# A change to a kernel

A Trainium2 kernel in raw Bass. Each change is traced through the code before it is run; then its result is given, and at the end why.

## The inputs

From the reference program:

~~~python
D_MODEL = 1024
BATCH = 1
SEQ = 256
DEPTH = 2
N_EVEN = (DEPTH + 1) // 2
N_ODD = DEPTH // 2
D_A = D_MODEL // 2
D_B = D_MODEL // 2
CONV_A = 31
CONV_B = 3
D_IN_EVEN = 2 * D_A + 3 * D_B
D_RNN = D_MODEL
RNN_BLOCK = 256
RNN_HEADS = D_RNN // RNN_BLOCK
CONV_C = 4
LRU_C = 8.0
N_EXPERTS = 16
N_EXPERT_GROUPS = 4
EXPERTS_PER_GROUP = N_EXPERTS // N_EXPERT_GROUPS
TOP_K = 2
D_EXPERT = D_MODEL
MOE_BLOCK = 128
LN_EPS = 1e-5
ALPHA = (2.0 * DEPTH) ** 0.25
BETA = (8.0 * DEPTH) ** -0.25
HEAD_DIM = 64
A_HEADS = 4
IDX_HEADS = 8
IDX_DIM = 64
DSA_TOPK_MAX = 256
DSA_IDX_SCALE = (IDX_HEADS ** -0.5) * (IDX_DIM ** -0.5)
B_HEADS = 4
MOBA_BLOCK = 256
MOBA_TOPK = 3
MOBA_Q_CHUNK = 64
C_HEADS = 8
Q_BLOCK = 128
D_FF = 2816
ROPE_THETA = 10000.0
RMS_EPS = 1e-6
A_WIDTH = A_HEADS * HEAD_DIM
B_WIDTH = B_HEADS * HEAD_DIM
C_WIDTH = C_HEADS * HEAD_DIM
MIX_WIDTH = A_WIDTH + B_WIDTH + C_WIDTH
IN_WIDTH = sum(IN_SIZES)
_drawn_inputs = setup_inputs
def setup_inputs(seed=0):
    out = dict(first_inputs(seed))
    for name, value in second_inputs(seed + 1).items():
        if name != "x":
            out[name + "_2"] = value
    return out
def setup_inputs(seed=0):
    import zlib
    import numpy as np
    out = dict(_drawn_inputs(seed))
    spreads = {}
    factors = {'even_a_ln_g': 2.682,
     'even_a_ln_b': 2.754,
     'odd_b_gate_a': 7.209,
     'odd_b_gate_x': 6.414,
     'a_q_norm_2': 6.952,
     'a_k_norm_2': 7.623,
     'b_q_norm_2': 7.714,
     'b_k_norm_2': 7.604,
     'c_q_norm_2': 6.119,
     'c_k_norm_2': 6.311}
    for name, (base, spread) in spreads.items():
        noise = np.random.default_rng([zlib.crc32(name.encode()), seed]).standard_normal(out[name].shape)
        drawn = base * np.exp(spread * noise) if base else spread * noise
        out[name] = __import__('jax').numpy.asarray(drawn.astype(out[name].dtype))
    for name, factor in factors.items():
        out[name] = (out[name] * factor).astype(out[name].dtype)
    return out
~~~

## The kernel

This version passes the check below. Parts that the changes do not touch are left out, as marked.

~~~python
from contextlib import ExitStack
import concourse.bass as bass
from concourse import mybir
ALU = mybir.AluOpType
ACT = mybir.ActivationFunctionType
AX = mybir.AxisListType.X
F32 = mybir.dt.float32
F32R = mybir.dt.float32r
I32 = mybir.dt.int32
P = 128
SEQ = 256
TB = SEQ // P
D = 1024
KC = D // P
SLOT = 2048
RAW_SLOTS = 6
SPLIT_SLOTS = 3
AHEAD = 3
DEPTH = 2
ALPHA = (2.0 * DEPTH) ** 0.25
# ... lines 21 to 23 left out
CONV_A = 31
CONV_B = 3
# ... lines 26 to 34 left out
NE = 16
NG = 4
EPG = NE // NG
CAP = 64
ROUNDS = SEQ // CAP
MOE_ROWS = 4
# ... lines 41 to 46 stand in the diff
MOE_RAW_AT = MOE_OWN_AT + MOE_OWN
MOE_XT_AT = MOE_RAW_AT + RAW_SLOTS // 2
MOE_SLOTS = MOE_XT_AT + 1
D_FF = 2816
FF_COLS = 256
FF_GROUPS = D_FF // FF_COLS
FF_CHUNKS = 3 * FF_GROUPS
X_LAYERS = 5
HD = 64
IN_WIDTH = 3792
IN_COLS = 474
# ... lines 58 to 74 left out
OUT_CHUNKS = KC // 2
# ... lines 76 to 78 left out
C_ODD_OUT = C_ODD_IN + 2 * (2 * D // 512)
C_LAYERS = C_ODD_OUT + OUT_CHUNKS
C_FFN1 = 0
C_MIX_IN = C_FFN1 + FF_CHUNKS
C_MIX_OUT = C_MIX_IN + 2 * IN_GROUPS
C_FFN2 = C_MIX_OUT + KC
# ... lines 85 to 99 left out
class N:
    def __init__(self, base, *terms):
        self.base = base + sum(r * k for r, k in terms if isinstance(r, int))
        self.terms = tuple((r, k) for r, k in terms if not isinstance(r, int))
    def __add__(self, n):
        return N(self.base + n, *self.terms)
    def __sub__(self, n):
        return self + (-n)
    def times(self, m):
        return N(self.base * m, *[(r, k * m) for r, k in self.terms])
    def plus(self, reg, k):
        if isinstance(reg, int):
            return self + reg * k
        return N(self.base, *self.terms, (reg, k))
    @property
    def v(self):
        out = self.base
        for r, k in self.terms:
            out = r * k + out
        return out
# ... lines 120 to 125 left out
def build_program(nc, A, out):
    ctx = ExitStack()
    with ctx:
        base = (nc.sbuf_base + 63) // 64 * 64
        place = [base]
# ... lines 131 to 138 left out
        def sem(name):
            return ctx.enter_context(nc.semaphore(name))
        raw_base = place[0]
        raw = [at(f"raw{i}", [P, SLOT]) for i in range(RAW_SLOTS)]
        split_base = place[0]
        w_hi = [at(f"w_hi{i}", [P, SLOT], F32R) for i in range(SPLIT_SLOTS)]
        w_lo = [at(f"w_lo{i}", [P, SLOT], F32R) for i in range(SPLIT_SLOTS)]
        x = at("x", [P, TB, D])
        xt_base = place[0]
        xT_both = at("xT_both", [P, KC, 2, SEQ], F32R)
        xT_hi, xT_lo = xT_both[:, :, 0], xT_both[:, :, 1]
        ident = at("ident", [P, P])
# ... lines 151 to 167 left out
        onec = at("onec", [P, 1])
        stats = at("stats", [P, TB, 2, 6])
        mv = at("mv", [P, TB, 2])
        std = at("std", [P, TB])
        squares = at("squares", [P, 4])
        rstd = at("rstd", [P, TB])
# ... lines 174 to 179 left out
        count_i = at("count_i", [P, 1], I32)
        region = place[0]
        xp = nc.alloc_sbuf_tensor_at("xp", [P, TB, D], F32, offset=region)
        lng = at("lng", [P, D])
        lnb = at("lnb", [P, D])
        region1 = place[0]
        place[0] = region1
# ... lines 187 to 198 left out
        place[0] = region1
        u_rec = at("u_rec", [P, 2, TB, 512])
        place[0] = region1
# ... lines 202 to 206 left out
        place[0] = at_conv
        lru_r = at("lru_r", [P, KC, SEQ])
        place[0] = after_conv
# ... lines 210 to 213 left out
        place[0] = (nc.sbuf_usable_end - 2 * SLOT * 4) // 32 * 32
        gate_w = [at(f"gate_w{i}", [P, SLOT]) for i in range(2)]
        place[0] = region
        yT = nc.alloc_sbuf_tensor_at("yT", [P, KC, SEQ], F32, offset=region)
        u_gate = at("u_gate", [P, 2, TB, 512])
        place[0] = region1
# ... lines 220 to 225 left out
        heT = at("heT", [P, KC, CAP])
        gated = Y = hid
        raw_xT = nc.alloc_sbuf_tensor_at("raw_xT", [P, KC, SEQ], F32, offset=xt_base)
# ... lines 229 to 234 stand in the diff
        gscore = at("gscore", [P, TB, NG])
        grank = at("grank", [P, TB, NG])
# ... lines 237 to 248 left out
        place[0] = region
# ... lines 250 to 260 left out
        place[0] = region
# ... lines 262 to 264 left out
        QK = at("QK", [P, TB, 2560])
# ... lines 266 to 275 left out
        place[0] = after_qkt
# ... lines 277 to 279 left out
        place[0] = after_qkt
        place[0] = after_mix
# ... lines 282 to 295 left out
        acc = ctx.enter_context(nc.psum_tensor("acc", [P, 4, 512], F32))
        W = ctx.enter_context(nc.psum_tensor("W", [P, 4, 512], F32))
        landed = [sem(f"landed{i}") for i in range(RAW_SLOTS)]
        hi_ready = sem("hi_ready")
        lo_ready = sem("lo_ready")
        used = sem("used")
# ... lines 302 to 304 left out
        ident_ok = sem("ident_ok")
        vec_ps = sem("vec_ps")
        vecs_ok = sem("vecs_ok")
        wr_ok = sem("wr_ok")
        xt_ps, xt_hi_s, xt_lo_s = sem("xt_ps"), sem("xt_hi_s"), sem("xt_lo_s")
        tm_act = sem("tm_act")
        vec_in = sem("vec_in")
        ln_in = sem("ln_in")
        ln_mv, ln_std, ln_rs = sem("ln_mv"), sem("ln_std"), sem("ln_rs")
        ln_acc0, ln_raw, ln_turned, ln_copied = sem("ln_acc0"), sem("ln_raw"), sem("ln_turned"), sem("ln_copied")
        ln_x0 = sem("ln_x0")
        x_ready = sem("x_ready")
        ev = {n: sem("ev_" + n) for n in ("pad", "a", "bx", "tp", "tr", "product", "summed", "conv", "back", "mv", "std", "an", "an_ps", "silu", "done")}
        od = {n: sem("od_" + n) for n in ("pad", "tp", "tr", "xc", "gates_in", "gates", "ri", "nla", "exp", "m2", "sqrt", "done", "sp", "sp2")}
# ... lines 319 to 324 stand in the diff
        mx = {n: sem("mx_" + n) for n in ("in", "sq", "ss", "std", "copied", "blank", "qkp", "qkd", "dup", "qkt", "qkta", "is", "relu",
                                          "bias", "wide", "decay", "decay_sb", "z", "ln", "s", "sb", "p", "t", "te", "o", "at", "cg", "ib")}
        ov = [{n: sem(f"ov{i}_" + n) for n in ("landed", "free", "tensor", "scalar", "vector")} for i in range(DEPTH)]
        stored = sem("stored")
        block = ctx.enter_context(nc.Block())
        def slot_of(c):
            return c.base % RAW_SLOTS
        def split_slot(c):
            return c.base % SPLIT_SLOTS
        def landed_count(c):
            return N(16 * (c.base // RAW_SLOTS + 1), *[(r, 16 * (k // RAW_SLOTS)) for r, k in c.terms])
        def moe_count(layer, m):
            slot = m % MOE_SLOTS
            a_layer = len(range(slot, MOE_LAYER, MOE_SLOTS))
            return 16 * (layer * a_layer + m // MOE_SLOTS + 1)
        def raw_freed(layer, i):
            return ring_freed(layer, MOE_RAW_AT + i // 2)
        def ring_freed(layer, slot):
            return MOE_LAYER * layer + MOE_LAYER - 1 - (MOE_LAYER - 1 - slot) % MOE_SLOTS + 1
# ... lines 344 to 346 left out
        def ov_done(o, step, k):
            engine = next(n for n, steps in OV_STEPS.items() if step in steps)
# ... lines 349 to 356 stand in the diff
            l, i = divmod(call.base - 4, 4)
            return 8 + 20 * l + (0, 4, 12, 16)[i]
        def root_count(call):
            l, i = divmod(call.base, 3)
# ... lines 361 to 378 left out
        def rotate(eng, src_at, dst_at, heads, scratch, between=None):
            w = heads * HD
            src = proj[:, :, src_at:src_at + w].rearrange("p b (h d) -> p b h d", d=HD)
            dst = QK[:, :, dst_at:dst_at + w].rearrange("p b (h d) -> p b h d", d=HD)
# ... lines 383 to 394 left out
        def _(sp):
            def load(c, src, shape, after_moe=None):
# ... lines 397 to 401 left out
                dst = raw[slot_of(c)][:, 0:k * n].rearrange("p (k n) -> p k n", k=k)
# ... lines 403 to 405 left out
            def projection(c0, w, groups, n, first=0, after_moe=None, order=range(KC), whole=0):
                for j in range(first, groups):
                    for half in range(2):
                        i = 2 * j + half
                        if RAW_SLOTS <= i < RAW_SLOTS + whole:
                            sp.wait_ge(used, (c0 + (i - RAW_SLOTS + 1)).v)
# ... lines 412 to 416 left out
            def out_pairs(c0, w, order):
                for i in range(OUT_CHUNKS):
                    load(c0 + i, rows(w, order[2 * i] * P, 2, 0, D), (2, D))
            def fetch(layer, m):
                e, i, q = m // MOE_CHUNKS, m % MOE_CHUNKS // MOE_Q, m % MOE_Q
# ... lines 422 to 428 stand in the diff
                first, second, third = sorted(range(MOE_RAW_AT, MOE_XT_AT), key=last_split)
                sp.wait_ge(lo_ready, last_split(first))
                fetch(layer, first)
                if layer == 0:
                    sp.wait_ge(lo_ready, last_split(second))
                    fetch(layer, second)
                sp.wait_ge(*last_own_free)
                fetch(layer, MOE_RAW_AT - 1)
                if layer:
                    sp.wait_ge(lo_ready, last_split(second))
# ... lines 439 to 441 left out
                sp.wait_ge(*region_free)
# ... lines 443 to 465 left out
            def ffn(c0, l, which):
# ... lines 467 to 469 left out
                def up(w, c, j):
                    src = w[:, bass.ds(j * FF_COLS, FF_COLS)].rearrange("(k p) n -> p k n", p=P)
# ... lines 472 to 475 left out
                def down(c, j):
                    src = wd[bass.ds(j * FF_COLS, FF_COLS), :].rearrange("(k p) n -> p k n", p=P)
# ... lines 478 to 533 left out
        def _(pool):
# ... lines 535 to 543 left out
            for i, names in enumerate(VEC_SETS):
                r = 0
                for name, n in names:
# ... lines 547 to 549 left out
                    src = flat.rearrange("(r c) -> r c", c=P)
# ... lines 551 to 574 left out
            def layer_norm(layer):
                pool.wait_ge(me["ga"], NE * (layer + 1))
                load_ln(2 * layer)
                pool.wait_ge(x_ready, 2 * layer + 2)
                load_ln(2 * layer + 1)
            pool.wait_ge(tm_act, 4)
            g.tensor_tensor(u_even[:, :, 1536:2048], u_even[:, :, 1536:2048], u_even[:, :, 2048:2560],
# ... lines 582 to 591 stand in the diff
                    src = A[name][bass.ds(l, 1)].rearrange("a d -> (a d)").partition_broadcast(P)
                    pool.dma_start(head_gain[:, i, :], src).then_inc(mx["in"], 16)
                for i, name in enumerate(("c_q_norm_2", "c_k_norm_2")):
                    for r in range(2):
                        pool.dma_start(c_gain[r * HD:(r + 1) * HD, i:i + 1], A[name][bass.ds(l, 1)].rearrange("a d -> d a")).then_inc(mx["in"], 16)
                src = A["forget_bias_2"][bass.ds(l, 1)].rearrange("a d -> (a d)").partition_broadcast(P)
                pool.dma_start(fb[:], src).then_inc(mx["in"], 16)
# ... lines 599 to 610 left out
        def _(act):
            s = nc.scalar
            def split(c, cols=SLOT, after_moe=None):
                if after_moe is not None:
                    act.wait_ge(moe_used, MOE_LAYER * (after_moe + 1))
                act.wait_ge(landed[slot_of(c)], landed_count(c).v)
                if c.terms or c.base >= SPLIT_SLOTS:
                    act.wait_ge(used, (c - (SPLIT_SLOTS - 1)).v)
                s.activation(w_hi[split_slot(c)][:, 0:cols], raw[slot_of(c)][:, 0:cols], ACT.Copy).then_inc(hi_ready, 1)
# ... lines 620 to 631 left out
            def layer_norm_router(layer):
# ... lines 633 to 637 left out
                                     W[:, 2 * b + h, :].rearrange("p (k t) -> p k t", k=4), ACT.Copy).then_inc(ln_copied, 1)
                act.drain()
                act.wait_ge(ln_mv, 3 * layer + 1)
# ... lines 641 to 646 stand in the diff
            def upper(q, src):
                s.activation(xT_hi[:, 2 * q:2 * q + 2, :], src.rearrange("p (a t) -> p a t", a=2), ACT.Copy).then_inc(xt_hi_s, 1)
# ... lines 649 to 654 left out
            act.sem_inc(hi_ready, 1)
# ... lines 656 to 667 left out
            def channels(i):
                act.wait_ge(ev["tp"], i + 1)
                for kk in range(2):
                    c = 2 * i + kk
                    dst = (aT[:, c % 4, CONV_A - 1:], bxT[:, c % 4, CONV_B - 1:], bbT[:, c % 4, :])[c // 4]
# ... lines 673 to 765 left out
            def more_rounds(layer):
                o = ov[layer]
                with act.Fori(0, ROUNDS - 1) as r:
                    with act.Fori(0, NE) as e:
                        k = N(0, (r, NE), (e, 1))
                        act.wait_ge(*ov_done(o, "gathered", k))
                        s.activation(xe[0][:, :, 0:CAP], W[:, 3, :].rearrange("p (k t) -> p k t", t=CAP), ACT.Copy).then_inc(o["scalar"], 1)
# ... lines 773 to 777 left out
                        s.activation(gated[:], W[:, 0, :], ACT.Silu).then_inc(o["scalar"], 1)
                        act.wait_ge(o["free"], (k.times(24) + (3 * KC + 1)).v)
                        s.activation(Y[:], W[:, 2, :], ACT.Copy, scale=gslot[:]).then_inc(o["scalar"], 1)
            def whole_copies(b):
                for h in range(2):
                    act.wait_ge(xt_ps, turned_already(N(2)) + 2 * b + h + 1)
# ... lines 784 to 789 stand in the diff
            whole_copies(0)
            split(N(C_ODD_IN + 2))
# ... lines 792 to 794 left out
            for q in range(4):
                s.activation(xT_hi[:, 2 * q:2 * q + 2, :], whole_xT[:, 2 * q:2 * q + 2, :], ACT.Copy).then_inc(xt_hi_s, 1)
            act.wait_ge(od["pad"], 1)
            def columns(j):
                act.wait_ge(used, C_ODD_IN + 2 * j + 2)
                for b in range(TB):
                    dst = (u_rec, u_gate)[j // 2][:, j % 2, b, :]
# ... lines 802 to 848 left out
            gelu(2)
            gelu(3)
# ... lines 851 to 867 stand in the diff
                act.wait_ge(rm["row"], (at0 + 1).v)
                s.activation(root_row[:], acc[:, 0, 0:SEQ], ACT.Copy).then_inc(rm["row_in"], 1)
            def mean_squares(call):
                act.wait_ge(x_ready, (call + X_LAYERS).v)
# ... lines 872 to 874 left out
                s.activation(std[:], squares[:, 0:TB], ACT.Sqrt, bias=rmeps[:]).then_inc(rm["std"], 1)
# ... lines 876 to 878 left out
            def ffn(c0, g0, last):
                def silu(f, n):
# ... lines 881 to 887 stand in the diff
                    for t in range(2):
                        c = (c0 + (2 + 3 * t)).plus(i, 6)
# ... lines 890 to 902 left out
            def mixer(l, c0):
# ... lines 904 to 912 left out
                def evict(j, last=False):
# ... lines 914 to 916 left out
                    for b in range(TB):
                        done = s.activation(proj[:, b, IN_COLS * j:IN_COLS * (j + 1)], W[:, (2 * j + b) % 4, 0:IN_COLS],
# ... lines 919 to 1008 left out
                for k in range(2, KC - 1):
                    split(c0 + (C_MIX_OUT + k + AHEAD), D if k + AHEAD < KC else SLOT)
            for l in range(DEPTH):
                c0 = N(C_LAYERS).plus(l, LAYER_CHUNKS)
                if l == 0:
                    block_root(1, 1)
# ... lines 1015 to 1020 stand in the diff
                    turned(N(5, (l, 4)), gain_of("mix_norm_2", l), b)
                split(c0 + (C_FFN1 + FF_CHUNKS - 1 + AHEAD))
                mean_squares(N(1, (l, 3)))
                mixer(l, c0)
# ... lines 1025 to 1030 stand in the diff
                    root_table()
                    for k in range(AHEAD - 1):
                        split(c0 + (LAYER_CHUNKS + k))
        @block.vector
        def _(dve):
            v = nc.vector
            def rest(c, cols=SLOT):
                dve.wait_ge(hi_ready, (c + 1).v)
                v.tensor_tensor(w_lo[split_slot(c)][:, 0:cols], raw[slot_of(c)][:, 0:cols],
                                w_hi[split_slot(c)][:, 0:cols].bitcast(F32), ALU.subtract).then_inc(lo_ready, 1)
# ... lines 1041 to 1055 left out
            def layer_norm_router(layer, count):
# ... lines 1057 to 1067 left out
                v.drain().then_inc(ln_mv, 1)
                dve.wait_ge(ln_std, 3 * layer + 1)
                v.reciprocal(rstd[:], std[:])
                v.drain()
                v.scalar_tensor_tensor(nmr[:], mv[:, :, 0], -1.0, rstd[:], ALU.mult, ALU.mult)
                v.drain().then_inc(ln_rs, 1)
                wide = [P, TB, NE]
                v.tensor_tensor(router_fix[:], router_sums[:, 0, layer].unsqueeze(1).to_broadcast(wide), nmr[:].unsqueeze(2).to_broadcast(wide), ALU.mult)
# ... lines 1076 to 1101 stand in the diff
            v.memset(onec[:], 1.0)
            v.memset(aT[:, :, 0:CONV_A - 1], 0.0)
            v.memset(bxT[:, :, 0:CONV_B - 1], 0.0)
            v.drain().then_inc(ev["pad"], 1)
            dve.wait_ge(x_in, 16)
            dve.sem_inc(x_ready, 1)
            def lower(q, src, count):
                dve.wait_ge(xt_hi_s, count)
                v.tensor_tensor(xT_lo[:, 2 * q:2 * q + 2, :], src.rearrange("p (a t) -> p a t", a=2), xT_hi[:, 2 * q:2 * q + 2, :].bitcast(F32),
                                ALU.subtract).then_inc(xt_lo_s, 1)
            lower(2, W[:, 2, :], 1)
            lower(3, W[:, 3, :], 2)
            dve.sem_inc(lo_ready, 1)
# ... lines 1115 to 1118 left out
            def convolve(first, last_tap):
                for k in range(first, last_tap):
                    for c in range(4 if k >= CONV_A_PE else 2):
                        tap = vec("even_a_dw", 4 * k + c)
                        src = aT[:, c, k:k + SEQ]
# ... lines 1124 to 1154 left out
            for k in range(CONV_B):
                for c in range(4):
                    tap = vec("even_b_dw", 4 * k + c)
                    src = bxT[:, c, k:k + SEQ]
# ... lines 1159 to 1168 left out
            v.tensor_tensor(xT_lo[:, 4:8, :], cb[:], xT_hi[:, 4:8, :].bitcast(F32), ALU.subtract).then_inc(ev["done"], 1)
# ... lines 1170 to 1191 left out
            v.tensor_tensor(xT_lo[:, 0:4, :], a2[:], xT_hi[:, 0:4, :].bitcast(F32), ALU.subtract).then_inc(ev["done"], 1)
# ... lines 1193 to 1226 left out
            def experts(layer):
                i = layer
                dve.wait_ge(rt["logits"], i + 1)
                wide = [P, TB, NE]
# ... lines 1231 to 1256 left out
                v.scalar_tensor_tensor(pos[:, :, 0:NE], W[:, 1, 0:TB * NE].rearrange("p (b e) -> p b e", b=TB), 1.0, top2[:],
                                       ALU.add, ALU.mult)
                v.tensor_reduce(count_max[:], W[:, 1, TB * NE:(TB + 1) * NE], AX, ALU.max)
                v.drain()
                v.tensor_scalar(pos[:, :, 0:NE], pos[:, :, 0:NE], -1.0, None, ALU.add)
# ... lines 1262 to 1267 stand in the diff
                    v.drain()
                    for b in range(TB):
                        v.scalar_tensor_tensor(x[:, b, :], x[:, b, :], rstd[:, b:b + 1], lnb[:], ALU.mult, ALU.add)
                    v.drain().then_inc(x_ready, 1)
                def pick_tokens(e):
                    for b in range(TB):
                        last = v.tensor_scalar(pick[e % 4][:, b, :], slot_ids[:, 0, :], pos[:, b, e:e + 1], None, ALU.is_equal)
                    last.then_inc(me["pick"], 1)
# ... lines 1276 to 1295 left out
            def more_rounds(layer):
                o = ov[layer]
                dve.wait_ge(me["sc"], NE * (layer + 1))
                with dve.Fori(0, ROUNDS - 1) as r:
                    with dve.Fori(0, NE) as e:
# ... lines 1301 to 1309 left out
                        dve.wait_ge(*ov_done(o, "hidden_turned", k))
                        v.tensor_copy(heT[:].rearrange("p (h k) t -> p k h t", h=2),
# ... lines 1312 to 1319 stand in the diff
            rest(N(C_ODD_IN + 2))
            for q in range(4):
                dve.wait_ge(xt_hi_s, turned_already(N(2)) + q + 1)
                own = slice(2 * q, 2 * q + 2)
                v.tensor_tensor(xT_lo[:, own, :], whole_xT[:, own, :], xT_hi[:, own, :].bitcast(F32), ALU.subtract).then_inc(xt_lo_s, 1)
            def convolve(h):
                for k in range(CONV_C):
                    for c in range(4 * h, 4 * h + 4):
                        tap = vec("odd_c_dw", 8 * k + c)
                        src = xrT[:, c, k:k + SEQ]
# ... lines 1330 to 1341 left out
                v.tensor_tensor(xT_lo[:, own], xc[:, own], xT_hi[:, own].bitcast(F32), ALU.subtract).then_inc(od["done"], 1)
# ... lines 1343 to 1378 left out
            halves_of(4, 2)
            halves_of(6, 2)
# ... lines 1381 to 1389 stand in the diff
                v.scalar_tensor_tensor(x[:, 0, :], sums[:, 0:2, :].rearrange("p a n -> p (a n)"), scale, x[:, 0, :], ALU.mult, ALU.add)
                v.drain().then_inc(rm["x0"], 1)
            def add_second(count, sums=acc):
                scale = half_root[:, 1:2] if sums is acc else 1.0
                dve.wait_ge(used, count.v)
                v.scalar_tensor_tensor(x[:, 1, 0:512], sums[:, 2, :], scale, x[:, 1, 0:512], ALU.mult, ALU.add)
                v.drain().then_inc(rm["x1a"], 1)
                v.scalar_tensor_tensor(x[:, 1, 512:], sums[:, 3, :], scale, x[:, 1, 512:], ALU.mult, ALU.add)
                v.drain().then_inc(x_ready, 1)
            def reciprocal_root(count, blocks):
                dve.wait_ge(rm["std"], count)
                v.reciprocal(rstd[:, blocks], std[:, blocks])
                v.drain().then_inc(rm["rs"], 1)
            def inverse_roots(call):
                dve.wait_ge(rm["std"], root_count(call) + 1)
# ... lines 1405 to 1408 left out
                last.then_inc(rm["xd"], 1)
                v.tensor_scalar(half_root[:], rstd[:], 0.5, None, ALU.mult)
            def turned_x(call, gain):
                scaled(N(4 + 4 * (call.base // 3) + (0, 1, 3)[call.base % 3]), gain)
            def gain_of(name, l):
# ... lines 1414 to 1423 stand in the diff
                def up_sums(f, sm, n):
                    dve.wait_ge(sm, n.v)
                    v.tensor_reduce(up_sum[:, f, :], W[:, 2 * f + 1, :].rearrange("p (h t) -> p t h", h=2), AX, ALU.add)
                    v.drain().then_inc(ff["h"], 1)
                def hidden(parity, f, n):
                    dve.wait_ge(ff["sg"], (n + (f + 1)).v)
                    v.tensor_tensor(hb[:, f, :], up_sum[:, f, :], sg[:, f, :], ALU.mult)
                    v.drain()
                    hi, lo = hT_hi[:, parity, f, :], hT_lo[:, parity, f, :]
                    v.tensor_copy(hi, hb[:, f, :])
                    v.drain()
# ... lines 1435 to 1445 stand in the diff
                group(0, g0, c0, c0 + 3, g0.base // (2 * FF_GROUPS) + 1)
                rest(c0 + 4)
# ... lines 1448 to 1459 left out
            def mixer(l, c0):
# ... lines 1461 to 1469 left out
                def normalise(r, between=None):
# ... lines 1471 to 1475 left out
                    for b in range(TB):
                        heads = proj[:, b, at0:at0 + n * HD]
                        dst = heads if r < 2 else QK[:, b, 1536:2560]
# ... lines 1479 to 1515 left out
                def finish(u):
# ... lines 1517 to 1520 left out
                    for r in range(2):
                        dst = attn[:, b, 256 * grp:256 * (grp + 1)].rearrange("p (a r d) -> p r a d", r=2, d=HD)[:, r]
# ... lines 1523 to 1603 left out
                for u in range(8):
# ... lines 1605 to 1615 left out
                    if u == 7:
                        rest(c0 + (C_MIX_OUT + AHEAD), D)
                    finish(u)
                attention_rests((3,))
                for k in range(1, KC - 2):
                    rest(c0 + (C_MIX_OUT + k + AHEAD), D if k + AHEAD < KC else SLOT)
# ... lines 1622 to 1630 stand in the diff
                ffn(c0 + C_FFN1, N(0, (l, 4 * FF_GROUPS)), False)
                add_first(N(1, (l, 3)))
                turned(N(5, (l, 4)), gain_of("mix_norm_2", l), 0)
# ... lines 1634 to 1652 left out
        def _(pe):
# ... lines 1654 to 1667 left out
            def wait_block(call, b, kc):
                if kc % 2 == 0:
                    pe.wait_ge(xt_lo_s, turned_already(call) + 4 * b + kc // 2 + 1)
            def idle_products(n, bank):
                for _ in range(n):
                    t.matmul(bank.rearrange("p (a k) -> p a k", a=4), zeros[:], zeros[:].unsqueeze(1).to_broadcast([P, 4, P]),
                             start=True, stop=True)
# ... lines 1675 to 1678 left out
            def half_group(c0, j, half, n, turned=None):
# ... lines 1680 to 1683 left out
                hi, lo = w_hi[split_slot(c)], w_lo[split_slot(c)]
# ... lines 1685 to 1691 left out
            def into_acc(c, kn, a_hi, a_lo, first, final, ends=None, midway=None, sums=acc):
                pe.wait_ge(lo_ready, (c + 1).v)
                hi, lo = w_hi[split_slot(c)], w_lo[split_slot(c)]
                steps = [(k, b) for b in range(TB) for k in range(kn)] if final else [(k, b) for k in range(kn) for b in range(TB)]
                for k, b in steps:
                    tok = slice(b * P, (b + 1) * P)
                    st, sp_ = first and k == 0, final and k == kn - 1
                    for n in range(2):
                        cols = slice(k * D + 512 * n, k * D + 512 * (n + 1))
                        t.matmul(sums[:, 2 * b + n, :], a_hi(k)[:, tok], hi[:, cols], start=st, stop=False)
                        t.matmul(sums[:, 2 * b + n, :], a_hi(k)[:, tok], lo[:, cols], start=False, stop=False)
                    for n in range(2):
                        cols = slice(k * D + 512 * n, k * D + 512 * (n + 1))
# ... lines 1705 to 1840 left out
            def experts(layer):
# ... lines 1842 to 1863 left out
                idle_products(6, W[:, 0, :])
                pe.wait_ge(me["pick"], NE * layer + 2)
                pe.wait_ge(me["xp"], layer + 1)
# ... lines 1867 to 1880 stand in the diff
                    tokens = xe[e // 2 % 2][:, :, CAP * (e % 2):CAP * (e % 2 + 1)]
                    for q in range(MOE_Q):
                        pe.wait_ge(me["xe"], NE * layer + 2 * (e // 2) + q + 1)
# ... lines 1884 to 1889 stand in the diff
                        pair = e // 2 + 1
                        pe.wait_ge(me["pick"], NE * layer + 2 * pair + 2)
                        pe.wait_ge(me["xe"], NE * layer + e + 2)
                        gather_pair(pair, e % 2, 3)
# ... lines 1894 to 1904 stand in the diff
                pe.sem_inc(o["free"], 1)
                with pe.Fori(0, ROUNDS - 1) as r:
                    with pe.Fori(0, NE) as e:
                        k = N(0, (r, NE), (e, 1))
                        def row(i, bank, stationary, kc):
# ... lines 1910 to 1952 left out
            def gate_products(h):
                pe.wait_ge(od["xc"], h // 2 + 1)
                for jc in range(2):
# ... lines 1956 to 1958 left out
                    for part in range(2):
                        for ic in range(2):
                            cols = slice((2 * h + ic) * 256 + jc * P, (2 * h + ic) * 256 + (jc + 1) * P)
# ... lines 1962 to 1990 left out
            for i, ready in enumerate((1, 1, 2, 3)):
# ... lines 1992 to 1995 left out
                pe.wait_ge(od["done"], ready)
                into_acc(N(C_ODD_OUT + i), 2, lambda k: xT_hi[:, 2 * i + k, :], lambda k: xT_lo[:, 2 * i + k, :], i == 0, i == OUT_CHUNKS - 1,
# ... lines 1998 to 2003 stand in the diff
                        if first:
                            wait_block(call, 0, kc)
                        cols = slice(kc * FF_COLS + f * P, kc * FF_COLS + (f + 1) * P)
                        wide, narrow = W[:, bank, :], W[:, bank, 0:SEQ]
                        if kc < KC - 1:
                            t.matmul(wide, hi[:, cols], xT_both[:, kc].rearrange("p h t -> p (h t)"), start=(kc == 0), stop=False)
                            t.matmul(narrow, lo[:, cols], xT_hi[:, kc, :], start=False, stop=False)
                        else:
                            t.matmul(narrow, lo[:, cols], xT_hi[:, kc, :], start=False, stop=False)
# ... lines 2013 to 2019 stand in the diff
                            pe.wait_ge(ff["h"], (n + (f + 1 - 2)).v)
                        if f == 0:
                            pe.wait_ge(lo_ready, (c + (i + 1)).v)
                        columns(c + i, f, 2 * f + i, first and f == 0 and i == 0).then_inc(used if f else ff["first"], 1)
                def down(c, parity, n, first, final, midway=None):
                    pe.wait_ge(ff["hT"], n.v)
                    into_acc(c, 2, lambda k: hT_hi[:, parity, k, :], lambda k: hT_lo[:, parity, k, :], first, final, rm["acc0"] if final else None, midway)
                def root_products():
                    pe.wait_ge(rm["xd"], norm_count)
                    for b in range(TB):
                        last = t.matmul(acc[:, 0, b * P:(b + 1) * P], tri[:, P:2 * P], inv_root[:, b, :], start=True, stop=True)
                    last.then_inc(rm["row"], 1)
                after = {4: 0, 7: 2, 8: 3, 11: 5}[call.base]
                if after_mixer(call):
# ... lines 2034 to 2041 stand in the diff
                def group(c, j_par, n, first):
                    up(c, n)
                    down(c + 2, j_par, n, first, False)
# ... lines 2045 to 2050 left out
            def mixer(l, c0):
# ... lines 2052 to 2054 left out
                def first_half(half, b):
                    pe.wait_ge(lo_ready, (c + half + 1).v)
                    hi, lo = w_hi[split_slot(c + half)], w_lo[split_slot(c + half)]
# ... lines 2058 to 2215 left out
def kernel(**inputs):
# ... lines 2217 to 2222 left out
    for name, a in {**inputs, "rope_cos": cos, "rope_sin": sin}.items():
        a = np.ascontiguousarray(a)
        arrays[f"in_{name}"] = a
        A[name] = nc.dram_tensor(f"in_{name}", a.shape, mybir.dt.from_np(a.dtype), kind="ExternalInput").ap()
# ... lines 2227 to 2230 left out
~~~

## The check

Each version is built for the chip and then run in the instruction-level simulator with its race detector on. The run must end, and the outputs must be finite and agree with the reference within bounds. A version can fail by a data race, a semaphore race, a deadlock, NaN or inf, wrong values, a read of memory that it has not written, or a refusal by the build. The simulator fills memory that was never written with NaN and refuses most reads of bytes that still belong to an earlier tile.

## Change 1, to the kernel above

~~~diff
--- before.py
+++ after.py
@@ -41,6 +41,7 @@
 MOE_Q = KC // MOE_ROWS
 MOE_CHUNKS = 3 * MOE_Q
 MOE_LAYER = NE * MOE_CHUNKS
+MOE_BY_ROW = 3
 MOE_OWN = 3
 MOE_SPLIT_AT = 0
 MOE_OWN_AT = MOE_SPLIT_AT + SPLIT_SLOTS
@@ -229,6 +230,7 @@
         prob = at("prob", [P, TB, NE])
         rmax = at("rmax", [P, TB])
         rsum = at("rsum", [P, TB])
+        alpha_ident = nc.alloc_sbuf_tensor_at("alpha_ident", [P, P], F32, offset=place[0])
         cmp = at("cmp", [P, TB * NG, 4, 8])
         rank = at("rank", [P, TB, NE])
         top2 = at("top2", [P, TB, NE])
@@ -319,6 +321,7 @@
         rt = {n: sem("rt_" + n) for n in ("sums", "logits", "max", "exp", "chosen", "ranks", "ready")}
         me = {n: sem("me_" + n) for n in ("xp", "pick", "ga", "xe", "pt", "pte", "sg", "h", "tr", "hT", "y", "sc")}
         moe_landed = [sem(f"moe_landed{i}") for i in range(MOE_SLOTS)]
+        moe_last = [[sem(f"moe_last{i}_{k}") for k in range(MOE_ROWS - 1)] for i in range(MOE_BY_ROW)]
         moe_used = sem("moe_used")
         rm = {n: sem("rm_" + n) for n in ("std", "rs", "xd", "acc0", "x0", "x1a", "row", "row_in")}
         ff = {n: sem("ff_" + n) for n in ("first", "gate", "sg", "h", "hT")}
@@ -349,8 +352,10 @@
             steps = OV_STEPS[engine]
             return o[engine], (k.times(len(steps)) + (steps.index(step) + 1)).v
         def crowded(eng, layer):
+            return eng.If(largest(eng, layer) > CAP)
+        def largest(eng, layer):
             eng.wait_ge(rt["ready"], layer + 1)
-            return eng.If(eng.value_load(count_i[0:1, 0:1], min_val=0, max_val=SEQ) > CAP)
+            return eng.value_load(count_i[0:1, 0:1], min_val=0, max_val=SEQ)
         def turned_already(call):
             if call.base < 4:
                 return 2 * call.base
@@ -422,7 +427,11 @@
                 slot = m % MOE_SLOTS
                 dst = moe_ring[slot][:].rearrange("p (k n) -> p k n", k=MOE_ROWS)
                 src = A[("moe_w1", "moe_w3", "moe_w2")[i]][layer, e, MOE_ROWS * P * q:MOE_ROWS * P * (q + 1), :].rearrange("(p k) n -> p k n", k=MOE_ROWS)
-                sp.dma_start(dst, src).then_inc(moe_landed[slot], 16)
+                if m >= MOE_LAYER - MOE_BY_ROW:
+                    for k in range(MOE_ROWS):
+                        sp.dma_start(dst[:, k], src[:, k]).then_inc((moe_last[m - MOE_LAYER] + [moe_landed[slot]])[k], 16)
+                else:
+                    sp.dma_start(dst, src).then_inc(moe_landed[slot], 16)
             def moe(layer, c_end, last_own_free, region_free):
                 def last_split(m):
                     return max(c_end - (c_end - 1 - i) % RAW_SLOTS for i in (2 * (m - MOE_RAW_AT), 2 * (m - MOE_RAW_AT) + 1))
@@ -582,10 +591,6 @@
                             ALU.mult).then_inc(ev["bx"], 1)
             for layer in range(DEPTH):
                 layer_norm(layer)
-            c = N(C_LAYERS)
-            pool.wait_ge(hi_ready, (c + 1).v)
-            g.tensor_tensor(w_lo[split_slot(c)][:], raw[slot_of(c)][:], w_hi[split_slot(c)][:].bitcast(F32),
-                            ALU.subtract).then_inc(lo_ready, 1)
             for l in range(DEPTH):
                 pool.wait_ge(x_ready, (N(X_LAYERS - 1, (l, 3))).v)
                 for i, name in enumerate(("a_q_norm_2", "a_k_norm_2", "b_q_norm_2", "b_k_norm_2")):
@@ -641,6 +646,9 @@
                 s.activation(std[:], mv[:, :, 1], ACT.Sqrt, bias=lneps[:]).then_inc(ln_std, 1)
                 act.wait_ge(ln_rs, layer + 1)
                 s.activation(std[:, 0:1], onec[:], ACT.Exp)
+            def root_table():
+                s.activation(std[:, 0:1], onec[:], ACT.Sqrt)
+                act.drain()
             def block_root(layer, b):
                 act.wait_ge(ln_mv, 3 * layer + b + 2)
                 s.activation(std[:, b:b + 1], mv[:, b, 1:2], ACT.Sqrt, bias=lneps[:]).then_inc(ln_std, 1)
@@ -784,6 +792,7 @@
                     s.activation(whole_xT[:, 4 * h:4 * h + 4, b * P:(b + 1) * P],
                                  acc[:, 2 * b + h, :].rearrange("p (k t) -> p k t", k=4), ACT.Copy).then_inc(ln_copied, 1)
             experts(0)
+            root_table()
             act.sem_inc(hi_ready, 1)
             act.sem_inc(hi_ready, 1)
             block_root(0, 0)
@@ -851,17 +860,17 @@
             split(c + 11)
             layer_norm_router(1)
             experts(1)
+            root_table()
             split(N(C_LAYERS))
             block_root(1, 0)
             split(N(C_LAYERS + 1))
-            def root_table():
-                s.activation(std[:, 0:1], onec[:], ACT.Sqrt)
             def rms(call):
                 act.wait_ge(x_ready, (call + X_LAYERS).v)
                 for b in range(TB):
                     s.activation(square_out[:, b, :], x[:, b, :], ACT.Square, scale=D ** -0.5, accum_out=squares[:, b:b + 1])
                 act.drain()
                 s.activation(std[:], squares[:, 0:TB], ACT.Sqrt, bias=rmeps[:]).then_inc(rm["std"], 2)
+                s.activation(squares[:, 3:4], onec[:], ACT.Silu)
             def turned_x(call, gain):
                 scaled(N(4 + 4 * (call.base // 3) + (0, 1, 3)[call.base % 3]), gain)
             def row_of_roots(at0):
@@ -881,7 +890,6 @@
                     act.wait_ge(ff["gate"], (n + (f + 1)).v)
                     s.activation(sg[:, f, :], gate_sum[:, f, :], ACT.Silu).then_inc(ff["sg"], 1)
                 silu(0, g0)
-                split(c0 + 3)
                 silu(1, g0)
                 split(c0 + 4)
                 with act.Fori(0, (FF_GROUPS - 3) // 2) as i:
@@ -1015,6 +1023,7 @@
                 turned_x(N(0, (l, 3)), gain_of("ffn1_norm_2", l))
                 split(c0 + (AHEAD - 1))
                 rms(N(0, (l, 3)))
+                split(c0 + AHEAD)
                 row_of_roots(N(0, (l, 2)))
                 ffn(c0 + C_FFN1, N(0, (l, 4 * FF_GROUPS)), False)
                 for b in range(TB):
@@ -1025,6 +1034,7 @@
                 turned_x(N(2, (l, 3)), gain_of("ffn2_norm_2", l))
                 split(c0 + (C_MIX_OUT + KC - 1 + AHEAD))
                 rms(N(2, (l, 3)))
+                split(c0 + (C_FFN2 + AHEAD))
                 row_of_roots(N(1, (l, 2)))
                 ffn(c0 + C_FFN2, N(2 * FF_GROUPS, (l, 4 * FF_GROUPS)), True)
                 if l < DEPTH - 1:
@@ -1076,26 +1086,24 @@
                 v.drain()
                 v.tensor_tensor(router_fix[:], router_fix[:], router_sums[:, 1, layer].unsqueeze(1).to_broadcast(wide), ALU.add)
                 v.drain()
-            def norm_block(layer, b, done, between=None):
-                dve.wait_ge(*((me["sc"], NE * (layer + 1)) if b else (ln_acc0, 2 * layer + 2)))
-                v.scalar_tensor_tensor(x[:, b, :], x[:, b, :], ALPHA, acc[:, 2 * b:2 * b + 2, :].rearrange("p a n -> p (a n)"),
-                                       ALU.mult, ALU.add)
-                v.drain()
-                if between is not None:
-                    between()
-                for n in range(2):
-                    v.bn_stats(stats[:, b, n, :], x[:, b, 512 * n:512 * (n + 1)])
-                v.drain()
-                v.bn_aggr(mv[:, b, :], stats[:, b, :, :].rearrange("p a s -> p (a s)"))
-                v.drain().then_inc(ln_mv, 1)
-                if b == 0:
-                    dve.wait_ge(ln_in, 64 * (layer + 1))
-                v.scalar_tensor_tensor(x[:, b, :], x[:, b, :], mv[:, b, 0:1], lng[:], ALU.subtract, ALU.mult)
-                dve.wait_ge(ln_std, 3 * layer + b + 2)
-                v.reciprocal(rstd[:, b:b + 1], std[:, b:b + 1])
-                v.drain()
-                v.scalar_tensor_tensor(x[:, b, :], x[:, b, :], rstd[:, b:b + 1], lnb[:], ALU.mult, ALU.add)
-                v.drain().then_inc(done, 1)
+            def norm_blocks(layer, first, second=x_ready):
+                def sums(b):
+                    return acc[:, 2 * b:2 * b + 2, :].rearrange("p a n -> p (a n)")
+                for b in range(TB):
+                    dve.wait_ge(*((me["sc"], NE * (layer + 1)) if b else (ln_acc0, 2 * layer + 2)))
+                    for n in range(2):
+                        v.bn_stats(stats[:, b, n, :], acc[:, 2 * b + n, :])
+                    v.drain()
+                    v.bn_aggr(mv[:, b, :], stats[:, b, :, :].rearrange("p a s -> p (a s)"))
+                    v.drain().then_inc(ln_mv, 1)
+                dve.wait_ge(ln_in, 64 * (layer + 1))
+                for b, done in ((0, first), (1, second)):
+                    v.scalar_tensor_tensor(x[:, b, :], sums(b), mv[:, b, 0:1], lng[:], ALU.subtract, ALU.mult)
+                    dve.wait_ge(ln_std, 3 * layer + b + 2)
+                    v.reciprocal(rstd[:, b:b + 1], std[:, b:b + 1])
+                    v.drain()
+                    v.scalar_tensor_tensor(x[:, b, :], x[:, b, :], rstd[:, b:b + 1], lnb[:], ALU.mult, ALU.add)
+                    v.drain().then_inc(done, 1)
             v.memset(zeros[:].bitcast(F32), 0.0)
             v.memset(lneps[:], LN_EPS)
             v.memset(rmeps[:], RMS_EPS)
@@ -1262,6 +1270,7 @@
                 v.tensor_copy(count_i[:], count_max[:])
                 v.drain().then_inc(rt["ready"], 1)
                 def normalise_x():
+                    v.tensor_scalar(alpha_ident[:], ident[:], ALPHA, None, ALU.mult)
                     dve.wait_ge(ln_in, 64 * layer + 32)
                     for b in range(TB):
                         v.scalar_tensor_tensor(x[:, b, :], x[:, b, :], mv[:, b, 0:1], lng[:], ALU.subtract, ALU.mult)
@@ -1312,8 +1321,7 @@
                                       W[:, 0, :].rearrange("p (k h t) -> p k h t", h=2, t=CAP)).then_inc(o["vector"], 1)
                         dve.wait_ge(*ov_done(o, "added", k))
             experts(0)
-            norm_block(0, 0, ln_x0)
-            norm_block(0, 1, x_ready)
+            norm_blocks(0, ln_x0)
             v.memset(xrT[:, :, 0:CONV_C - 1], 0.0).then_inc(od["pad"], 1)
             dve.sem_inc(lo_ready, 1)
             dve.sem_inc(lo_ready, 1)
@@ -1381,9 +1389,7 @@
             rest(c + 11)
             layer_norm_router(1, C_ODD_OUT + OUT_CHUNKS)
             experts(1)
-            norm_block(1, 0, rm["x0"])
-            def norm_second():
-                norm_block(1, 1, x_ready)
+            norm_blocks(1, rm["x0"])
             def add_first(call, sums=acc):
                 scale = half_root[:, 0:1] if sums is acc else 1.0
                 dve.wait_ge(rm["acc0"], call.v)
@@ -1414,10 +1420,11 @@
                 a = VEC_AT[name]
                 return lambda k: vecs[:, l * KC + a + k:l * KC + a + k + 1]
             def ffn(c0, g0, last):
-                def gate_sums(f, sm, n, row=None):
+                def gate_sums(f, sm, n, freed=None, row=None):
                     dve.wait_ge(sm, n.v)
                     v.tensor_reduce(gate_sum[:, f, :], W[:, 2 * f, :].rearrange("p (h t) -> p t h", h=2), AX, ALU.add)
                     if row is not None:
+                        rest(freed)
                         dve.wait_ge(rm["row_in"], row)
                     v.drain()
                     v.tensor_tensor(gate_sum[:, f, :], gate_sum[:, f, :], root_row[:], ALU.mult).then_inc(ff["gate"], 1)
@@ -1435,11 +1442,11 @@
                     v.tensor_tensor(lo, hb[:, f, :], hi.bitcast(F32), ALU.subtract)
                     v.drain().then_inc(ff["hT"], 1)
                 def group(parity, n, c, freed=None, row=None):
-                    gate_sums(0, ff["first"], n + 1, row)
+                    gate_sums(0, ff["first"], n + 1, freed, row)
                     up_sums(0, ff["first"], n + 2)
                     hidden(parity, 0, n)
                     gate_sums(1, used, c + 1)
-                    if freed is not None:
+                    if freed is not None and row is None:
                         rest(freed)
                     up_sums(1, used, c + 2)
                     hidden(parity, 1, n)
@@ -1622,9 +1629,8 @@
             for l in range(DEPTH):
                 c0 = N(C_LAYERS).plus(l, LAYER_CHUNKS)
                 if l == 0:
-                    norm_second()
                     turned_x(N(0), gain_of("ffn1_norm_2", l))
-                    dve.wait_ge(lo_ready, (c0 + 1).v)
+                    rest(c0)
                 rest(c0 + 1)
                 rest(c0 + 2)
                 inverse_roots(N(0, (l, 3)))
@@ -1867,14 +1873,24 @@
                 gather_pair(0, 0, 3)
                 gather_pair(0, 1, 2)
                 def chunk(m, bank, stationary, q):
-                    pe.wait_ge(moe_landed[m % MOE_SLOTS], moe_count(layer, m))
                     for k in range(MOE_ROWS):
+                        by_row = MOE_BY_ROW + m - MOE_LAYER
+                        if by_row >= 0 and k < MOE_ROWS - 1:
+                            pe.wait_ge(moe_last[m - MOE_LAYER][k], 16 * (layer + 1))
+                        elif by_row >= 0 or k == 0:
+                            pe.wait_ge(moe_landed[m % MOE_SLOTS], moe_count(layer, m))
                         last = halves(bank, stationary, MOE_ROWS * q + k, moe_ring[m % MOE_SLOTS], k * D)
                     return last.then_inc(moe_used, 1)
                 def add_expert(e):
                     pe.wait_ge(me["pte"], NE * layer + e + 1)
                     pe.wait_ge(me["y"], NE * layer + e + 1)
                     scatter(me["sc"], first=(e == 0), ends=ln_acc0 if e == NE - 1 else None)
+                def add_residual():
+                    pe.wait_ge(x_ready, 2 * layer + 2)
+                    for b in range(TB):
+                        for n in range(2):
+                            t.matmul(acc[:, 2 * b + n, :], alpha_ident[:], x[:, b, 512 * n:512 * (n + 1)],
+                                     start=False, stop=False, skip_group_check=True)
                 for e in range(NE):
                     one = NE * layer + e + 1
                     m = MOE_CHUNKS * e
@@ -1884,6 +1900,8 @@
                         chunk(m + q, 0, tokens, q)
                         if q == 0 and e:
                             add_expert(e - 1)
+                        if q == 0 and e == NE - 1:
+                            add_residual()
                     for q in range(MOE_Q):
                         chunk(m + MOE_Q + q, 1, tokens, q)
                     if e + 2 < NE:
@@ -1894,11 +1912,13 @@
                     pe.wait_ge(me["h"], one)
                     turn_hidden().then_inc(me["tr"], 1)
                     turn_choice(pick[e % 4], gate[:, :, e:e + 1], 1).then_inc(me["pt"], 1)
+                    if e == NE - 1:
+                        count = largest(pe, layer)
                     pe.wait_ge(me["hT"], one)
                     for q in range(MOE_Q):
                         chunk(m + 2 * MOE_Q + q, 2, heT, q)
                 add_expert(NE - 1)
-                with crowded(pe, layer):
+                with pe.If(count > CAP):
                     more_rounds(layer)
             def more_rounds(layer):
                 o = ov[layer]
@@ -1998,6 +2018,23 @@
                          ln_acc0 if i == OUT_CHUNKS - 1 else None)
             experts(1)
             def ffn(c0, h0, call, norm_count, midway=None):
+                def first_gates(c):
+                    hi, lo = w_hi[split_slot(c)], w_lo[split_slot(c)]
+                    def cols(kc, f):
+                        return slice(kc * FF_COLS + f * P, kc * FF_COLS + (f + 1) * P)
+                    def wide(kc, f):
+                        return t.matmul(W[:, 2 * f, :], hi[:, cols(kc, f)], xT_both[:, kc].rearrange("p h t -> p (h t)"),
+                                        start=(kc == 0), stop=(kc == KC - 1))
+                    for f in range(2):
+                        for kc in range(KC - 1):
+                            if f == 0:
+                                wait_block(call, 0, kc)
+                            wide(kc, f)
+                    pe.wait_ge(lo_ready, (c + 1).v)
+                    for f in range(2):
+                        for kc in range(KC):
+                            t.matmul(W[:, 2 * f, 0:SEQ], lo[:, cols(kc, f)], xT_hi[:, kc, :], start=False, stop=False)
+                        wide(KC - 1, f).then_inc(used if f else ff["first"], 1)
                 def columns(c, f, bank, first=False):
                     hi, lo = w_hi[split_slot(c)], w_lo[split_slot(c)]
                     for kc in range(KC):
@@ -2013,7 +2050,11 @@
                             last = t.matmul(wide, hi[:, cols], xT_both[:, kc].rearrange("p h t -> p (h t)"), start=False, stop=True)
                     return last
                 def up(c, n, first=False):
-                    for f, i in ((0, 0), (1, 0), (0, 1), (1, 1)) if first else ((0, 0), (0, 1), (1, 0), (1, 1)):
+                    order = ((0, 0), (1, 0), (0, 1), (1, 1)) if first else ((0, 0), (0, 1), (1, 0), (1, 1))
+                    if first and call.base == 4:
+                        first_gates(c)
+                        order = order[2:]
+                    for f, i in order:
                         if first and (f, i) == (1, 1):
                             root_products()
                         if i == 0 and not first:
@@ -2034,8 +2075,9 @@
                     idle_products(3, acc[:, 3, :])
                 turn_pairs(call, 0, 2 * [(rm["x0"], after + 1)])
                 if call.base == 4:
-                    idle_products(10, acc[:, 0, :])
+                    idle_products(8, acc[:, 0, :])
                     turn_pairs(call, 1, 2 * [(x_ready, after + X_LAYERS)])
+                    idle_products(3, acc[:, 0, :])
                 else:
                     turn_pairs(call, 1, [(rm["x1a"], after), (x_ready, after + X_LAYERS)])
                 up(c0, h0, True)
~~~

### Trace

1. The hunks in order:
   - Constant `MOE_BY_ROW = 3`.
   - `alpha_ident` [P,P] F32 at the offset of `cmp`.
   - Nine semaphores `moe_last`.
   - `crowded` split into `crowded` and `largest`.
   - `fetch` sends the last three chunks as four row DMAs.
   - Pool loses its `w_lo` subtraction for chunk C_LAYERS.
   - `root_table` moves up, gains a drain, and is called after `experts(0)` and `experts(1)`.
   - `rms` gains a Silu into `squares[:, 3:4]`.
   - ACT `split(c0 + 3)` leaves `ffn` and goes before `row_of_roots`, twice.
   - `norm_blocks` replaces `norm_block` and reads `acc` directly.
   - `normalise_x` writes `alpha_ident`.
   - `gate_sums` calls `rest(freed)` early; DVE does `rest(c0)`.
   - PE: row waits in `chunk`, `add_residual`, early count load, `first_gates`, changed idle products.

2. Row DMAs. MOE_Q = 2, MOE_CHUNKS = 6, MOE_LAYER = 96, MOE_SLOTS = 10. For m = 93, 94, 95 the index `m - MOE_LAYER` is -3, -2, -1, which picks lists 0, 1, 2. Rows 0..2 raise their own semaphores by 16 and row 3 raises `moe_landed[slot]`. In `chunk`, `by_row` is 0, 1, 2 for these: rows 0..2 wait 16*(layer+1), and row 3 waits `moe_count`. For m = 93, slot 3 has 10 uses per layer and the count is 16*(10*layer + 10), still one increment of 16 per use. At m = 92 `by_row` is -1, so the old wait at k = 0 applies. No two DMAs in flight share a semaphore here. The three extra per slot are separate, as the Trainium skill's "DMA: Bandwidth & Descriptors" asks. The printed semaphore families come to roughly 150, under the 256 on the core, of which some are reserved.

3. `alpha_ident`. 512 bytes lie inside `cmp`, 8*4*8*4 = 1024 bytes. Does the write destroy a live `cmp`? It stands in `normalise_x`, which follows the ranks, the positions and `v.drain().then_inc(rt["ready"], 1)` on the same engine. PE reads it after `pe.wait_ge(x_ready, 2 * layer + 2)`, which `v.drain().then_inc(x_ready, 1)` raises after the write. The next `cmp` write belongs to layer 1, after `norm_blocks(0)` has waited on `me["sc"]`, later than PE's read.

4. `add_residual`. x_ready is 1 from `dve.sem_inc`, 2 after `normalise_x` of layer 0, 3 after `norm_blocks(0)`, 4 after layer 1's; the wait values 2 and 4 match. At e = 15, q = 0 it follows `add_expert(14)`; all four banks were started by `add_expert(0)`, so `start=False` adds. `add_expert(15)` then adds the last part and raises `ln_acc0` and `me["sc"]`. Operands are F32 [128,128] and [128,512] into one bank each. The sum is ALPHA*x plus the experts, the former value of x.

5. Could the x_ready wait make a cycle? `normalise_x` needs `ln_in` 64*layer+32, which Pool loads after `me["ga"]` reaches 16 per layer. PE issues its last gathers at e = 13 (`if e + 2 < NE`), before e = 15. The point in DVE's expert loop where `normalise_x` is called is left out. If it came after expert 15's products PE would stall; the printed lines do not show that.

6. `norm_blocks`. Block 0 statistics read banks 0 and 1 after `ln_acc0`, while PE may still write 2 and 3: different banks, no collision under the skill's "PSUM" page. `acc` is now read a second time, in `sums(b)`. Can PE overwrite it before then? For layer 1, turns wait on `rm["x0"]` and `x_ready`, raised after each block's read; the idle products go to bank 0 after the `rm["x0"]` wait. The `idle_products(3, acc[:, 3, :])` line sits under `if after_mixer(call)`; bases 7 and 11 are the calls that follow a mixer, so base 4 does not take it. For layer 0 the signals are `ln_x0` and `x_ready`, raised as late as before. x is written only after both waits, so PE's residual read has ended. Each statement has one PSUM tensor input.

7. `ln_mv` reaches 3*layer+2 and +3 without waiting for ACT; `block_root` gives `ln_std` the same values. For layer 1 ACT runs `split(C_LAYERS)`, `block_root(1,0)`, `split(C_LAYERS+1)`, `block_root(1,1)`; those splits need `landed` and older `used` only. No circle.

8. `rest(c0)` replaces Pool's increment, so `lo_ready` still reaches C_LAYERS+1 before `rest(c0+1)`. It stands after `turned_x`, whose PE transposes wait on `rm["x0"]` and `x_ready`, not on `lo_ready`.

9. `first_gates` reads `w_hi` before `lo_ready`. Who orders that read? ACT issues `split(N(C_LAYERS))` before the uppers of call 4. The uppers raise `xt_hi_s`, DVE's lowers follow, and `wait_block` waits on their `xt_lo_s`. ACT's queue is strict FIFO by the skill's PSUM page, though FIFO alone is an issue order; the kernel's own pattern of one increment after several ACT writes (`done` in `evict`) rests on the same completion order. Waits at kc = 0, 2, 4, 6 give +1 to +4, all four increments of call 4. All are met before f = 1 starts bank 2. `w_lo` is read after `lo_ready` c+1. Banks 0 and 2 start at kc = 0 and stop at kc = 7. The increments `ff["first"]` then `used` are unchanged in count.

10. Moved split. ACT `split(c0+3)` waits `used >= c0+1`, raised by PE's (1,0), which needs no `ff["h"]` when first. DVE in `gate_sums` then waits `hi_ready >= c0+4`. PE's (0,1) needs `lo_ready` c0+2, already done; `root_products` needs `rm["xd"]`, from the earlier `inverse_roots`. `row_of_roots` follows the split on ACT, and DVE's `row_in` wait follows `rest`. The chain moves forward. `row is None` guards a second `rest`. C_FFN2+3 follows C_MIX_OUT+KC-1+3 = C_FFN2+2 in order.

11. ACT scratch. `root_table` writes `std[:, 0:1]` after `ln_rs` showed the router reciprocal done and before `block_root` rewrites it. The Silu writes column 3; the printed Sqrt reads columns 0..1. PE's `count` is loaded after `rt["ready"]`, and layer 1's rewrite of `count_i` comes far later.

12. No failure is established. The riskiest new access is the `w_hi` read in `first_gates`, closed by `wait_block` through `xt_hi_s` behind the earlier split; next is the x_ready wait of step 5, whose DVE call place is not printed. The forecast is that the version passes.

Verdict before the run: it passes the check (chance of passing: 77 in 100).

### Result

The version passed the check. It also gave the right result on a Trainium2 chip.

## Why change 1 passed

A near version failed with a semaphore race:

~~~text
SemaphoreRace: PE (I-7874) waits for semaphore $189 moe_last0 >= 16, which can be met by SP (I-401) (incremented it to 16) and also by SP (I-411) (incremented it to 48): on hardware the wait may pass after either.
~~~

From that version to this one:

~~~diff
--- before.py
+++ after.py
@@ -322,5 +322,5 @@
         me = {n: sem("me_" + n) for n in ("xp", "pick", "ga", "xe", "pt", "pte", "sg", "h", "tr", "hT", "y", "sc")}
         moe_landed = [sem(f"moe_landed{i}") for i in range(MOE_SLOTS)]
-        moe_last = [sem(f"moe_last{i}") for i in range(MOE_ROWS - 1)]
+        moe_last = [[sem(f"moe_last{i}_{k}") for k in range(MOE_ROWS - 1)] for i in range(MOE_BY_ROW)]
         moe_used = sem("moe_used")
         rm = {n: sem("rm_" + n) for n in ("std", "rs", "xd", "acc0", "x0", "x1a", "row", "row_in")}
@@ -430,5 +430,5 @@
                 if m >= MOE_LAYER - MOE_BY_ROW:
                     for k in range(MOE_ROWS):
-                        sp.dma_start(dst[:, k], src[:, k]).then_inc((moe_last + [moe_landed[slot]])[k], 16)
+                        sp.dma_start(dst[:, k], src[:, k]).then_inc((moe_last[m - MOE_LAYER] + [moe_landed[slot]])[k], 16)
                 else:
                     sp.dma_start(dst, src).then_inc(moe_landed[slot], 16)
@@ -1877,5 +1877,5 @@
                         by_row = MOE_BY_ROW + m - MOE_LAYER
                         if by_row >= 0 and k < MOE_ROWS - 1:
-                            pe.wait_ge(moe_last[k], 16 * (MOE_BY_ROW * layer + by_row + 1))
+                            pe.wait_ge(moe_last[m - MOE_LAYER][k], 16 * (layer + 1))
                         elif by_row >= 0 or k == 0:
                             pe.wait_ge(moe_landed[m % MOE_SLOTS], moe_count(layer, m))
~~~

Twelve row DMAs, four for each chunk, load the last three chunks of a layer, and this is where it could most easily have broken. With `MOE_LAYER` 96 they are m = 93, 94 and 95, in ring slots 3, 4 and 5, so all three can be in flight together.

The near version kept one semaphore per row k for all three chunks and waited for `16 * (MOE_BY_ROW * layer + by_row + 1)`. The message reports `moe_last0 >= 16` as reachable by SP I-401, which took it to 16, and by I-411, which took it to 48. These are likely row 0 of chunks 93 and 95. A later chunk's increments could thus stand in for those of the same row of an earlier chunk.

Now `moe_last[m - MOE_LAYER]` selects list -3, -2 or -1, so each of rows 0 to 2 of each chunk has its own semaphore. The wait is `16 * (layer + 1)`, one DMA per layer. Row 3 uses `moe_landed[slot]`, distinct for slots 3, 4 and 5. Layer 1's loads raise the same semaphores again; the waits that hold those loads back are in lines left out, and the race detector found no layer 0 wait that they could meet.

The deciding rule is in the message and in the Trainium skill's "DMA: Bandwidth & Descriptors": where a wait counts only some of the DMAs in flight on its semaphore, another's increments can meet it; the page's cure is one semaphore per in-flight slot, not one per stream.

The trace in hindsight. The forecast was right. Step 2 decided it: separate lists for the three chunks and separate `moe_landed` slots. Recounted, its values hold: 96 chunks, ten slots, ten uses of slot 3 per layer. Step 5 rested on the unprinted place of the `normalise_x` call; the pass settles that it makes no deadlock in this run. Step 6's claim that "bases 7 and 11" follow a mixer was inferred, since the body of `after_mixer` is left out. Step 9 leaned on ACT completing its writes in order for the early `w_hi` read; the race detector accepted it, and the version also gave the right result on a chip.

To carry over. When one load is split into several DMAs with new semaphores, list every DMA that can be in flight at once and check, for each wait, that every increment of its semaphore that it does not count is ordered after the wait or after the increments that it counts.
